# A change to a kernel

A Trainium2 kernel in Tile. Each change is traced through the code before it is run; then its result is given, and at the end why.

## The inputs

From the reference program:

~~~python
D_MODEL = 1024
BATCH = 1
SEQ = 512
DEPTH = 2
N_A = DEPTH // 2
N_B = DEPTH - N_A
DIFF_HEADS = 8
DIFF_HEAD_DIM = 64
DIFF_V_DIM = 2 * DIFF_HEAD_DIM
DIFF_QK_WIDTH = DIFF_HEADS * 2 * DIFF_HEAD_DIM
DIFF_V_WIDTH = DIFF_HEADS * DIFF_V_DIM
MLA_HEADS = 8
MLA_NOPE = 128
MLA_ROPE = 64
MLA_V = 128
Q_LORA = 384
KV_LORA = 256
D_FF = 4 * D_MODEL
ROPE_THETA = 10000.0
EPS = 1e-6
SUBLN_EPS = 1e-5
Q_BLOCK = 128
kernel_name = "yoco_diffattn_mla_hybrid"
_drawn_inputs = setup_inputs
def setup_inputs(seed: int = 0) -> dict:
    key = jax.random.key(seed)
    ks = jax.random.split(key, 24)
    return {
        "x": jax.random.normal(ks[0], (BATCH, SEQ, D_MODEL), jnp.float32),
        "attn_norm_g": _g(ks[1], (DEPTH, D_MODEL)),
        "w_qkv_a": _w(ks[2], (N_A, D_MODEL, 2 * DIFF_QK_WIDTH + DIFF_V_WIDTH), D_MODEL),
        "lambda_q1": 0.1 * jax.random.normal(ks[3], (N_A, DIFF_HEAD_DIM), jnp.float32),
        "lambda_k1": 0.1 * jax.random.normal(ks[4], (N_A, DIFF_HEAD_DIM), jnp.float32),
        "lambda_q2": 0.1 * jax.random.normal(ks[5], (N_A, DIFF_HEAD_DIM), jnp.float32),
        "lambda_k2": 0.1 * jax.random.normal(ks[6], (N_A, DIFF_HEAD_DIM), jnp.float32),
        "subln_g": _g(ks[7], (N_A, DIFF_V_DIM)),
        "w_o_a": _w(ks[8], (N_A, DIFF_V_WIDTH, D_MODEL), DIFF_V_WIDTH),
        "kv_in_norm_g": _g(ks[9], (D_MODEL,)),
        "w_dkv": _w(ks[10], (D_MODEL, KV_LORA + MLA_ROPE), D_MODEL),
        "kv_norm_g": _g(ks[11], (KV_LORA,)),
        "w_ukv": _w(ks[12], (KV_LORA, MLA_HEADS * (MLA_NOPE + MLA_V)), KV_LORA),
        "w_dq": _w(ks[13], (N_B, D_MODEL, Q_LORA), D_MODEL),
        "q_norm_g": _g(ks[14], (N_B, Q_LORA)),
        "w_uq": _w(ks[15], (N_B, Q_LORA, MLA_HEADS * (MLA_NOPE + MLA_ROPE)), Q_LORA),
        "w_o_b": _w(ks[16], (N_B, MLA_HEADS * MLA_V, D_MODEL), MLA_HEADS * MLA_V),
        "mlp_norm_g": _g(ks[17], (DEPTH, D_MODEL)),
        "w_up": _w(ks[18], (DEPTH, D_MODEL, D_FF), D_MODEL),
        "w_down": _w(ks[19], (DEPTH, D_FF, D_MODEL), D_FF),
        "final_norm_g": _g(ks[20], (D_MODEL,)),
    }
def setup_inputs(seed=0):
    import zlib
    import numpy as np
    out = dict(_drawn_inputs(seed))
    spreads = {}
    factors = {'lambda_q1': 2.863,
     'lambda_q2': 8.0,
     'subln_g': 3.788,
     'kv_in_norm_g': 8.0,
     'kv_norm_g': 8.0,
     'q_norm_g': 8.0,
     'mlp_norm_g': 2.678,
     'final_norm_g': 2.941}
    for name, (base, spread) in spreads.items():
        noise = np.random.default_rng([zlib.crc32(name.encode()), seed]).standard_normal(out[name].shape)
        drawn = base * np.exp(spread * noise) if base else spread * noise
        out[name] = __import__('jax').numpy.asarray(drawn.astype(out[name].dtype))
    for name, factor in factors.items():
        out[name] = (out[name] * factor).astype(out[name].dtype)
    return out
~~~

## The kernel

This version passes the check below.

~~~python
import math
from contextlib import ExitStack
import numpy as np
import concourse.bass as bass
import concourse.tile as tile
from concourse import mybir
from concourse._compat import with_exitstack
F32 = mybir.dt.float32
F32R = mybir.dt.float32r
AF = mybir.ActivationFunctionType
ALU = mybir.AluOpType
P = 128
T = 512
NT = T // P
D = 1024
KD = D // P
DFF = 4096
NH = 8
HD = 64
EPS = 1e-6
SUBLN_EPS = 1e-5
LAMBDA_INIT = 0.8 - 0.6 * math.exp(-0.3 * 0)
SCALE_A = HD ** -0.5
SCALE_B = (128 + 64) ** -0.5
MASKED = -1e30
KEY_RESTS = 4
G_ATTN_A, G_ATTN_B, G_MLP_A, G_MLP_B, G_KVIN, G_KV, G_Q, G_SUB = 0, 8, 16, 24, 32, 40, 42, 45
G_ROWS = 46
class Engines:
    class Ordered:
        def __init__(self, owner, engine):
            self.owner, self.engine = owner, engine
        def __getattr__(self, name):
            op = getattr(self.engine, name)
            if not (self.owner.loads_kept if name == "dma_start" else self.owner.kept):
                return op
            def call(*args, **kw):
                return self.owner.tc.keep_in_program_order(op(*args, **kw))
            return call
    def __init__(self, tc):
        self.tc, self.kept, self.loads_kept = tc, False, False
        self.vector, self.scalar, self.tensor, self.gpsimd, self.sync = (
            self.Ordered(self, e) for e in (tc.nc.vector, tc.nc.scalar, tc.nc.tensor, tc.nc.gpsimd, tc.nc.sync))
class Weights:
    RAW, DEPTH = 4, 3
    def __init__(self, nc, pool, size):
        self.nc, self.pool, self.size = nc, pool, size
        self.specs, self.raws, self.parts = [], [], []
        self.taken = self.split = 0
        self.eng = nc.vector
    def add(self, name, shape, loads, beside=False, outs=None, eng=None):
        self.specs.append((name, shape, loads, beside, outs, eng or self.eng))
        return len(self.specs) - 1
    def tile(self, dt, name, tag, shape, bufs):
        n = shape[1] * shape[2]
        assert n <= self.size, (name, shape)
        t = self.pool.tile([P, self.size], dt, name=name, tag=tag, bufs=bufs)
        return t[:, :n].rearrange("p (a b) -> p a b", b=shape[2])
    def load(self, upto, queue=None):
        while len(self.raws) < min(upto, len(self.specs)):
            name, shape, loads, *_ = self.specs[len(self.raws)]
            raw = self.tile(F32, name + "r", "raw", shape, self.RAW)
            for to, src in loads:
                (queue or self.nc.sync).dma_start(raw[to], src)
            self.raws.append(raw)
    def prep_h(self, upto):
        while len(self.parts) < min(upto, len(self.specs)):
            n = len(self.parts)
            self.load(n + 1)
            name, shape, _, beside, outs, eng = self.specs[n]
            h = self.tile(F32R, name + "h", "wh", (P, shape[1], shape[2] * (2 if beside else 1)), self.DEPTH)
            l = h if beside else self.tile(F32R, name + "l", "wl", shape, self.DEPTH)
            for d, v in outs or [(lambda t: t[:, :, :shape[2]], lambda t: t)]:
                self.nc.scalar.copy(d(h), v(self.raws[n]))
            self.parts.append((h, l))
    def prep(self, upto):
        self.prep_h(upto)
        while self.split < min(upto, len(self.specs)):
            n = self.split
            name, shape, _, beside, outs, eng = self.specs[n]
            h, l = self.parts[n]
            to = l[:, :, shape[2]:] if beside else l
            for d, v in outs or [(lambda t: t[:, :, :shape[2]], lambda t: t)]:
                eng.tensor_sub(d(to), v(self.raws[n]), d(h).bitcast(F32))
            self.raws[n] = None
            self.split += 1
            self.load(n + 1 + self.RAW)
    def get(self, n):
        assert n == self.taken, (n, self.taken, self.specs[n][0])
        self.taken += 1
        self.prep(n + 1)
        got, self.parts[n] = self.parts[n], None
        return got
    def ahead(self):
        self.prep(self.taken + 1)
class Filler:
    def __init__(self, jobs):
        self.gen = self.chain(jobs)
        self.left = sum(c for c, _ in jobs)
        self.debt = 0.0
    @staticmethod
    def chain(jobs):
        for _, job in jobs:
            yield from job()
    def pull(self, us):
        self.debt += us
        while self.debt > 0:
            c = next(self.gen, None)
            if c is None:
                self.left = self.debt = 0.0
                return
            self.debt -= c
            self.left -= c
    def drain(self):
        self.pull(1e9)
class Later:
    def __init__(self):
        self.now, self.count, self.due = 0.0, 0, []
    def add(self, us, fn):
        self.count += 1
        self.due.append((self.now + us, self.count, fn))
        self.due.sort(key=lambda d: d[:2])
    def spent(self, us):
        self.now += us
        while self.due and self.due[0][0] <= self.now:
            self.due.pop(0)[2]()
    def flush(self):
        while self.due:
            self.due.pop(0)[2]()
class Weave:
    def __init__(self, later):
        self.active, self.later, self.fill = [], later, None
    def tick(self, share, fill):
        n = max(1, len(self.active))
        for t in list(self.active):
            if next(t, StopIteration) is StopIteration:
                self.active.remove(t)
            else:
                fill.pull(share / n)
        if not self.active:
            fill.pull(share)
    def run(self, tasks, per, fill, marks):
        total, n = fill.left, 0
        self.fill = fill
        while n < len(tasks) * per or self.active:
            if n % per == 0 and n < len(tasks) * per:
                self.active.insert(0, tasks[n // per])
            (n0, us0), (n1, us1) = next(((p, q) for p, q in zip(marks, marks[1:]) if n < q[0]), (marks[-1],) * 2)
            target = us1 if n1 == n0 else us0 + (us1 - us0) * (n + 1 - n0) / (n1 - n0)
            self.tick(max(0.0, target - (total - fill.left)), fill)
            n += 1
        fill.drain()
    def need(self, there):
        while not there():
            if self.fill.left > 0:
                self.fill.pull(3 * PASS * 512)
            else:
                self.later.flush()
def side(jobs, task, every):
    fill = Filler(jobs)
    while next(task, StopIteration) is not StopIteration:
        fill.pull(every)
    fill.drain()
ALL = slice(None)
UNIT = 1152
PASS = 0.000422
POOL, DVE = (lambda nc: nc.gpsimd), (lambda nc: nc.vector)
SPACE = 0.5
OUT_US = (2.3, 2.6)
ROPE_US = (7, 9.0)
AT_TABLES = 3.5
AT_B = (6.5, 10.0)
AT_U = (19.0, 22.0)
AT_C = (29.0, 30.5)
ROPE_E = (DVE, DVE)
W_E = DVE
FIRST_E = ()
FIRST_BE = ()
LAT_E = (DVE, DVE)
KV_TAGS = ("tr", "s")
V0_TAGS = ("o", "s")
QR_TAG = "tr"
OP_TAGS = ("acc", "s", "acc", "s", "acc")
FIRST_A, FIRST_B = 8.0, 6.0
LAG_A = (2, 1, 2, 2)
LAG_B = (1, 1, 2, 2)
LAG_N = (2, 2, 4, 1)
MARKS_A = ((0, 8.0), (56, 104.0), (76, 128.0))
MARKS_B = ((0, 3.0), (24, 22.5), (36, 36.2), (48, 38.0), (70, 54.0))
ORDER_A = (1, 2, 4, 3, 9, 5, 10, 6, 11, 7)
@with_exitstack
def trunk(ctx: ExitStack, tc: tile.TileContext, io: dict, out: bass.AP):
    nc = Engines(tc)
    PSUM = bass.MemoryType.PSUM
    const = ctx.enter_context(tc.tile_pool(name="const", bufs=1))
    wp = ctx.enter_context(tc.tile_pool(name="wp", bufs=1))
    ap = ctx.enter_context(tc.tile_pool(name="ap", bufs=1))
    ps = ctx.enter_context(tc.tile_pool(name="ps", bufs=1, space=PSUM))
    NBIG = 43
    BANKS = {"acc": 3, "s": 2, "tr": 2, "o": 1}
    def big(name, dt=F32):
        return ap.tile([P, T], dt, name=name, tag="big", bufs=NBIG)
    def small(name, n=8):
        return ap.tile([P, n], F32, name=name, tag="small", bufs=48)
    def bank(name, tag):
        return ps.tile([P, T], F32, name=name, tag=tag, bufs=BANKS[tag])
    def xs_set(name):
        t = [[ap.tile([P, 4, T], F32R, name=f"{name}{n}{m}", tag="xs", bufs=4) for m in "hl"] for n in range(2)]
        return t, [tuple(t[c // 4][m][:, c % 4, :] for m in range(2)) for c in range(KD)]
    W = Weights(nc, wp, UNIT)
    later = Later()
    weave = Weave(later)
    def w_view(w, c0, n, k0, nk):
        return w.rearrange("(k p) m -> p k m", p=P)[:, k0:k0 + nk, c0:c0 + n]
    def w_unit(w, c0, n, k0, nk, name, **kw):
        return W.add(name, (P, nk, n), [((ALL,), w_view(w, c0, n, k0, nk))], **kw)
    turned = [(lambda t: t.rearrange("p k (m j z) -> p (k m) j z", z=2, j=HD // 2),
               lambda t: t.rearrange("p k (m z j) -> p (k m) j z", z=2, j=HD // 2))]
    def w_units(w, c0, n, name, k0=0, nk=KD, step=4, **kw):
        return [(w_unit(w, c0, n, k, min(step, k0 + nk - k), f"{name}_{k}", **kw), k - k0, min(step, k0 + nk - k))
                for k in range(k0, k0 + nk, step)]
    def rsqrt_cols(dst, ms, eps, scale=None):
        n = ms.shape[1]
        e = small("rs_e", n)
        if scale is None:
            nc.vector.tensor_scalar_add(e, ms, eps)
        else:
            nc.vector.tensor_scalar(e, ms, scale, eps, op0=ALU.mult, op1=ALU.add)
        nc.gpsimd.tensor_tensor(dst, e, mhalf.to_broadcast([P, n]), op=ALU.pow)
    def transposes(dst, src_of, n=NT):
        for i in range(n):
            nc.tensor.transpose(dst[:, i * P:(i + 1) * P], src_of(i), ident)
    def row_ps(cols, name):
        dst = bank(name + "_ps", "tr")
        transposes(dst, lambda i: cols[:, i:i + 1].to_broadcast([P, P]))
        return dst
    def split_into(h, l, src, scale=None):
        if scale is None:
            nc.scalar.copy(h, src)
            nc.vector.tensor_sub(l, src, h.bitcast(F32))
        else:
            nc.scalar.activation(h, src, AF.Copy, scale=scale)
            nc.vector.scalar_tensor_tensor(l, src, scale, h.bitcast(F32), op0=ALU.mult, op1=ALU.subtract)
    def split(src, name, scale=None, tiles=None):
        h, l = tiles or (big(name + "h", F32R), big(name + "l", F32R))
        split_into(h, l, src, scale)
        return h, l
    def mm3(dst, a, b, start, stop):
        (ah, al), (bh, bl) = a, b
        nc.tensor.matmul(dst, ah, bh, start=start, stop=False)
        nc.tensor.matmul(dst, ah, bl, start=False, stop=False)
        nc.tensor.matmul(dst, al, bh, start=False, stop=stop)
        us = 3 * PASS * max(256, dst.shape[-1])
        later.spent(us)
        return us
    def sub(pair, *idx):
        return tuple(t[idx] for t in pair)
    def square_sum(src, accum, first, eng=POOL):
        if first:
            nc.scalar.activation(accum, src, AF.Square)
        else:
            sq = big("sq")
            nc.scalar.activation(sq, src, AF.Square)
            eng(nc).tensor_add(accum, accum, sq)
    def col_sums(src, dst, name):
        d = bank(name + "ps", "tr")
        for i in range(NT):
            nc.tensor.matmul(d[:, 2 * i:2 * i + 2], src[:, i * P:(i + 1) * P], ones[:, 0:2].bitcast(F32),
                             start=True, stop=True)
        nc.vector.tensor_copy(dst, d[:, 0:2 * NT:2])
    def project(units, xs, name, done, n_m=2):
        nk = sum(n for _, _, n in units)
        def job():
            dsts = [bank(f"{name}_{m}", "acc") for m in range(n_m)]
            for u, k0, n in units:
                w = W.get(u)
                for m in range(n_m):
                    for k in range(n):
                        yield mm3(dsts[m], sub(w, ALL, k, slice(m * P, (m + 1) * P)), xs[k0 + k],
                                  k0 + k == 0, k0 + k == nk - 1)
                        if m == k == 0:
                            W.ahead()
                    if k0 + n == nk:
                        done(m, dsts[m])
        return nk * n_m * 3 * PASS * T, job
    def values(units, wsel, xs, nk, rcol, got, name, tags=("acc", "acc")):
        def job(ws=None):
            if ws is None:
                ws = [(W.get(u), k0, n) for u, k0, n in units]
            for pr in range(2):
                vh, vl = big(f"{name}vh{pr}", F32R), big(f"{name}vl{pr}", F32R)
                dst = bank(f"{name}vps{pr}", tags[pr])
                for ii in range(2):
                    tok = slice((2 * pr + ii) * P, (2 * pr + ii + 1) * P)
                    for w, k0, n in ws:
                        for k in range(n):
                            yield mm3(dst[:, ii * 256:(ii + 1) * 256], sub(xs[k0 + k], ALL, tok),
                                      wsel(w, k), k0 + k == 0, k0 + k == nk - 1)
                for ii in range(2):
                    def part(ii=ii, dst=dst, vh=vh, vl=vl, pr=pr):
                        cols = slice(ii * 256, (ii + 1) * 256)
                        split_into(vh[:, cols], vl[:, cols], dst[:, cols],
                                   None if rcol is None else rcol[:, 2 * pr + ii:2 * pr + ii + 1])
                    later.add(ii * SPACE, part)
                later.add(SPACE, lambda vh=vh, vl=vl: got.append((vh, vl)))
                W.ahead()
        return nk * NT * 3 * PASS * 256, job
    def v_of(got):
        return lambda hh: lambda j: sub(got[j // 2], ALL, slice((j % 2) * 256 + hh * P, (j % 2) * 256 + (hh + 1) * P))
    def out_proj(w, heads, h0, n, finish, name, tags=("acc",)):
        step = 2
        units = [w_unit(w, m * P, step * P, h0, n, f"{name}w{h0}{m}") for m in range(0, KD, step)]
        def job():
            for at, u in enumerate(units):
                wu = W.get(u)
                for m in range(step):
                    c = step * at + m
                    dst = bank(f"{name}{h0}{c}", tags[c % len(tags)])
                    for k in range(n):
                        yield mm3(dst, sub(wu, ALL, k, slice(m * P, (m + 1) * P)), heads[h0 + k], k == 0, k == n - 1)
                        if m == k == 0:
                            W.ahead()
                    nc.vector.tensor_add(res[:, c, :], dst, res[:, c, :])
                    if finish is not None:
                        finish(c)
        return n * KD * 3 * PASS * T, job
    HALVES = (slice(0, HD), slice(HD, P))
    key_heads, keys_read = [], set()
    key_rests = [[const.tile([P, T], F32R, name=f"krest{n}{c}") for c in range(2)] for n in range(KEY_RESTS)]
    for pair in key_rests:
        for c in range(2):
            nc.gpsimd.memset(pair[c][HALVES[1 - c], :].bitcast(F32), 0.0)
    def stack_q(t, name):
        got = [big(f"{name}s{c}", F32R) for c in range(2)]
        def step(c):
            own, other, s = HALVES[c], HALVES[1 - c], got[c]
            nc.scalar.copy(s[own, :], t[own, :])
            nc.vector.tensor_sub(s[other, :], t[own, :], s[own, :].bitcast(F32))
        return got, [lambda: step(0), lambda: step(1)]
    def stack_k(t, name):
        at, old = len(key_heads), key_heads[-len(key_rests):]
        assert at < len(key_rests) or old[0] in keys_read, "the slot's last keys are still to be read"
        got = [[big(f"{name}d{c}", F32R) for c in range(2)], key_rests[at % len(key_rests)]]
        key_heads.append(int(name[1:]))
        def step(c):
            own, other = HALVES[c], HALVES[1 - c]
            s, rest = got[0][c], got[1][c]
            nc.scalar.copy(s[own, :], t[own, :])
            nc.scalar.copy(s[other, :], t[own, :])
            nc.vector.tensor_sub(rest[own, :], t[own, :], s[own, :].bitcast(F32))
        return got, [lambda: step(0), lambda: step(1)]
    def plain(t, name):
        h, l = big(name + "h", F32R), big(name + "l", F32R)
        return (h, l), [lambda: split_into(h, l, t)]
    def mm2(dst, q, k, rest, tok, n, start):
        nc.tensor.matmul(dst, q[:, tok], k[:, :n], start=start, stop=False)
        nc.tensor.matmul(dst, q[:, tok], rest[:, :n], start=False, stop=True)
        later.spent(2 * PASS * max(256, n))
    def rope(src, tabs, got, name, parts=plain):
        cosr, sinr = tabs
        t, sw = big(name + "t"), big(name + "sw")
        def turn():
            ROPE_E[0](nc).tensor_mul(sw, sw, sinr)
        later.add(0, lambda: nc.vector.stream_shuffle(sw, src, [r ^ 1 for r in range(32)]))
        later.add(SPACE, lambda: nc.vector.tensor_mul(t, src, cosr))
        later.add(2 * SPACE, turn)
        later.add(ROPE_US[0], lambda: ROPE_E[1](nc).tensor_add(t, t, sw))
        def done():
            pair, steps = parts(t, name)
            for n, step in enumerate(steps + [lambda: got.append(pair)]):
                later.add(min(n, len(steps) - 1) * SPACE, step)
        later.add(ROPE_US[1], done)
    def tables(rb, name):
        cosr, sinr = big(name + "c"), big(name + "s")
        nc.vector.tensor_mul(cosr, cos0, rb)
        nc.vector.tensor_mul(sinr, sin0, rb)
        return cosr, sinr
    def wait(ticks):
        for _ in range(ticks):
            yield
    def softmax_parts(s, i, scale, total, name):
        n = P * (i + 1)
        st = small(name + "st", 1)
        sm = big(name + "sm")
        nc.vector.tensor_tensor_reduce(
            sm[:, :n], s[:, :n], mask[:, T - n:], -scale, 3e38, ALU.add, ALU.min, st)
        nc.scalar.activation(sm[:, :n], sm[:, :n], AF.Exp, bias=st, scale=-1.0, accum_out=total)
        return sm
    class Head:
        def __init__(self, name, at, quarter, hh):
            self.name, self.at, self.quarter, self.hh = name, at, quarter, hh
            self.o = self.a = None
    def attend(hd, a, i, lag):
        name, gq, ii = hd.name, i // 2, i % 2
        if ii == 0:
            hd.a = [ap.tile([P, 4, 2 * P], F32R, name=f"{name}at{n}{gq}", tag=f"at{n}", bufs=2) for n in "hl"]
        ath, atl = hd.a
        tr = bank(f"{name}tr{i}", "tr")
        transposes(tr, lambda j: a[:, j * P:(j + 1) * P], i + 1)
        cols = (ALL, slice(0, i + 1), slice(ii * P, (ii + 1) * P))
        src = tr[:, :(i + 1) * P].rearrange("p (j q) -> p j q", q=P)
        nc.scalar.copy(ath[cols], src)
        nc.vector.tensor_sub(atl[cols], src, ath[cols].bitcast(F32))
        if ii == 0:
            return
        yield from wait(lag)
        if gq == 0:
            hd.o = bank(name + "o", "o")
        weave.need(lambda: len(hd.quarter.v) == 2)
        vs = hd.quarter.vs(hd.hh)
        for j in range(i + 1):
            lo = P if j == i else 0
            mm3(hd.o[:, gq * 2 * P + lo:(gq + 1) * 2 * P], vs(j), (ath[:, j, lo:], atl[:, j, lo:]), j == 0, j == i)
    def task_a(hd, i, heads):
        name, n, tok = hd.name, P * (i + 1), slice(i * P, (i + 1) * P)
        qt = hd.quarter
        weave.need(lambda: len(qt.qs) > hd.hh and len(qt.ks) > hd.hh)
        q, k = qt.qs[hd.hh], qt.ks[hd.hh]
        if i == 0:
            hd.z = small(name + "z", 4)
        z0, z1 = hd.z[:, i:i + 1], small(name + "z1", 1)
        got = []
        for c in range(2):
            s = bank(f"{name}s{i}{c}", "s")
            mm2(s[:, :n], q[c], k[0][c], k[1][c], tok, n, True)
            got.append(softmax_parts(s, i, SCALE_A, (z0, z1)[c], f"{name}{i}{c}"))
        if i == NT - 1:
            keys_read.add(hd.at)
        yield from wait(LAG_A[1])
        p0, p1 = got
        f = small(name + "f", 1)
        nc.vector.reciprocal(f, z1)
        nc.vector.tensor_scalar(f, f, z0, nlam, op0=ALU.mult, op1=ALU.mult)
        nc.vector.scalar_tensor_tensor(p0[:, :n], p1[:, :n], f, p0[:, :n], op0=ALU.mult, op1=ALU.add)
        yield from wait(LAG_A[2])
        yield from attend(hd, p0, i, LAG_A[3])
        if i < NT - 1:
            return
        yield from wait(LAG_N[0])
        osb = big(name + "osb")
        nc.scalar.copy(osb, hd.o)
        yield from wait(LAG_N[1])
        otok = bank(name + "otok", "tr")
        transposes(otok, lambda j: osb[:, j * P:(j + 1) * P])
        ss, r = small(name + "ss", 4), small(name + "r", 4)
        junk = big(name + "junk")
        for j in range(NT):
            cols = slice(j * P, (j + 1) * P)
            nc.scalar.activation(junk[:, cols], otok[:, cols], AF.Square, accum_out=ss[:, j:j + 1])
        e = small(name + "e", 4)
        nc.vector.scalar_tensor_tensor(e, hd.z, SUBLN_EPS, hd.z, op0=ALU.mult, op1=ALU.mult)
        nc.vector.scalar_tensor_tensor(e, ss, 1.0 / P, e, op0=ALU.mult, op1=ALU.add)
        nc.gpsimd.tensor_tensor(r, e, mhalf.to_broadcast([P, 4]), op=ALU.pow)
        yield from wait(LAG_N[2] + LAG_N[3])
        rbo = row_ps(r, name + "rb")
        nc.vector.scalar_tensor_tensor(osb, osb, gsub, rbo, op0=ALU.mult, op1=ALU.mult)
        heads[hd.at] = split(osb, name + "on")
    def task_b(hd, i, heads):
        name, n, tok = hd.name, P * (i + 1), slice(i * P, (i + 1) * P)
        qt = hd.quarter
        weave.need(lambda: len(qt.qs) > hd.hh and len(qt.ks) > hd.hh and qt.qr and krs)
        s = bank(f"{name}s{i}", "s")
        mm3(s[:, :n], sub(qt.qs[hd.hh], ALL, tok), sub(qt.ks[hd.hh], ALL, slice(0, n)), True, False)
        mm2(s[:, :n], qt.qr[0][hd.hh], *krs[0], tok, n, False)
        tot, rcp = small(name + "tot", 1), small(name + "rc", 1)
        p = softmax_parts(s, i, SCALE_B, tot, f"{name}{i}")
        yield from wait(LAG_B[1])
        nc.vector.reciprocal(rcp, tot)
        nc.vector.tensor_scalar_mul(p[:, :n], p[:, :n], rcp)
        yield from wait(LAG_B[2])
        yield from attend(hd, p, i, LAG_B[3])
        if i == NT - 1:
            yield from wait(LAG_N[0])
            heads[hd.at] = split(hd.o, name + "on")
    w_qkv = io["w_qkv_a"].rearrange("o d m -> (o d) m")
    w_oa = io["w_o_a"].rearrange("o d m -> (o d) m")
    w_dkv, w_ukv = io["w_dkv"], io["w_ukv"]
    w_dq = io["w_dq"].rearrange("o d m -> (o d) m")
    w_uq = io["w_uq"].rearrange("o d m -> (o d) m")
    w_ob = io["w_o_b"].rearrange("o d m -> (o d) m")
    class Quarter:
        def __init__(self):
            self.qs, self.ks, self.v = [], [], []
            self.vs = v_of(self.v)
            self.qr = []
    xs_a, xs_m0, xs_q, xs_kv, xs_m1 = [], [], [], [], []
    rt, heads_a, heads_b = [], [None] * NH, [None] * NH
    r0 = small("r0", 4)
    def v_job(qt):
        pieces = [(lambda t, k=k: t[:, k:k + 2, :256],) * 2 for k in (0, 2)] if qt == 0 else None
        return values(w_units(w_qkv, 2 * D + 256 * qt, 256, f"wv{qt}", outs=pieces), lambda w, k: sub(w, ALL, k),
                      xs_a, KD, r0, quarters_a[qt].v, f"va{qt}")
    def qk_jobs(h):
        q = quarters_a[h // 2]
        return [project(w_units(w_qkv, at + P * h, P, f"w{nm}{h}", step=KD, outs=turned), xs_a, f"{nm}{h}",
                        lambda m, dst, nm=nm, got=got, parts=parts: rope(dst, rt, got, f"{nm}{h}", parts), n_m=1)
                for at, nm, got, parts in ((0, "q", q.qs, stack_q), (D, "k", q.ks, stack_k))]
    def split_for(xm, gi, ssq):
        def finish(c):
            split_into(*xm[c], res[:, c, :], g(gi + c))
            square_sum(res[:, c, :], ssq[0], c == 0)
        return finish
    ssq_m0, ssq_b, ssq_m1 = [], [], []
    W.eng = W_E(nc)
    quarters_a = [Quarter() for _ in range(4)]
    first_a = [v_job(0)]
    first_a += qk_jobs(0)
    fill_a = []
    for n in ORDER_A:
        fill_a += qk_jobs(n) if n < NH else [v_job(n - NH)]
    for u, e in enumerate(FIRST_E):
        W.specs[u] = W.specs[u][:-1] + (e(nc),)
    fill_a.append(out_proj(w_oa, heads_a, 0, 4, None, "oa"))
    W.eng = nc.vector
    last_a = [out_proj(w_oa, heads_a, 4, 4, split_for(xs_m0, G_MLP_A, ssq_m0), "oa", OP_TAGS)]
    r2b = []
    def hidden(w_up, xs, half, hid, name):
        def done(m, dst):
            a = big(name + "a")
            nc.scalar.activation(a, dst, AF.Relu)
            nc.vector.tensor_mul(a, dst, a)
            hid.append(split(a, name + "h", tiles=key_rests[len(hid)] if len(hid) < len(key_rests) else None))
        return [project(w_units(w_up, half * 2048 + mp * 256, 256, f"{name}u{half}{mp}"), xs, f"{name}u{half}{mp}", done)
                for mp in range(8)]
    def down_features(w_dn, hid, half, finish, name):
        def done(mp, m, dst):
            c = 2 * mp + m
            t = big(name + "t")
            nc.vector.tensor_mul(t, dst, r2b[0])
            (nc.gpsimd if half == 0 else nc.vector).tensor_add(res[:, c, :], res[:, c, :], t)
            if finish is not None:
                finish(c)
        return [project(w_units(w_dn, mp * 256, 256, f"{name}d{half}{mp}", k0=16 * half, nk=16), hid, f"{name}d{half}{mp}",
                        lambda m, dst, mp=mp: done(mp, m, dst)) for mp in range(4)]
    def finish_b(c):
        split_into(*xs_q[c], res[:, c, :], g(G_ATTN_B + c))
        xs_kv.append(split(res[:, c, :], f"xkv{c}", g(G_KVIN + c)))
        square_sum(res[:, c, :], ssq_b[0], c == 0)
    hid0 = [[], []]
    up0, down0 = [None, None], [None, None]
    for half in range(2):
        up0[half] = hidden(io["w_up"][0], xs_m0, half, hid0[half], "m0")
        down0[half] = down_features(io["w_down"][0], hid0[half], half, finish_b if half else None, "m0")
    us, cs, raw_u, raw_c = [], [], [], []
    spare_pairs = list(key_rests)
    ssq_u, ssq_c = [], []
    krs, tkq = [], {}
    def raw_latent(to, gains, ssq):
        def done(m, dst):
            t = big(f"lat{gains}{m}")
            nc.scalar.activation(t, dst, AF.Copy, scale=g(gains + m))
            to.append(t)
            square_sum(dst, ssq[0], m == 0, LAT_E[1])
        return done
    dq = project(w_units(w_dq, 0, 384, "wdq", step=3), xs_q, "dq", raw_latent(raw_u, G_Q, ssq_u), n_m=3)
    dkv = project(w_units(w_dkv, 0, 256, "wdkv"), xs_kv, "dkv", raw_latent(raw_c, G_KV, ssq_c))
    kr_u = w_unit(w_dkv, 256, HD, 0, KD, "wkr", beside=True,
                  outs=[(lambda t: t[:, :, :HD].rearrange("p k (j z) -> p k j z", z=2),
                         lambda t: t.rearrange("p k (z j) -> p k j z", z=2))])
    def kr_done(dst):
        lo, kr = big("krlo"), big("kr")
        nc.scalar.copy(lo[0:HD, :], dst[HD:P, :])
        nc.vector.tensor_add(kr[0:HD, :], dst[0:HD, :], lo[0:HD, :])
        nc.scalar.copy(kr[HD:P, :], kr[0:HD, :])
        rope(kr, tkq["k"], krs, "kr")
    def kr_job():
        w, _ = W.get(kr_u)
        dst = bank("kr_ps", "acc")
        for k in range(KD):
            xh, xl = xs_kv[k]
            if k:
                nc.tensor.matmul(dst[0:HD, :], w[:, k, 0:HD], xl, start=False, stop=False)
            nc.tensor.matmul(dst, w[:, k, :], xh, start=k == 0, stop=k == KD - 1)
            if k == 0:
                nc.tensor.matmul(dst[0:HD, :], w[:, k, 0:HD], xl, start=False, stop=False)
            later.spent(2 * PASS * T)
            yield 2 * PASS * T
            if k == 0:
                W.ahead()
        kr_done(dst)
    krj = (2 * KD * PASS * T, kr_job)
    def kvq_jobs(qt):
        q = Quarter()
        def pairs(w, k, at):
            return sub(w, ALL, k, slice(at, at + P))
        def heads_mul(kind, units, sel, xin, nk, got, nm):
            def job():
                w = W.get(units)
                for hh in range(2):
                    dst = bank(f"{nm}{qt}{hh}", KV_TAGS[hh % len(KV_TAGS)] if qt == 0 else "acc")
                    for k in range(nk):
                        yield mm3(dst, pairs(w, k, sel(hh)), xin[k], k == 0, k == nk - 1)
                    if hh == 0:
                        W.ahead()
                    got.append(split(dst, f"{nm}{qt}{hh}"))
                if kind == "q":
                    dst = bank(f"qr{qt}", QR_TAG if qt == 0 else "acc")
                    for k in range(nk):
                        yield mm3(dst, pairs(w, k, 2 * P), xin[k], k == 0, k == nk - 1)
                    rope(dst, (cos0, sin0), q.qr, f"qr{qt}", stack_q)
                else:
                    w4 = tuple(t.rearrange("p k (h m) -> p k h m", h=2) for t in w)
                    _, v = values(None, lambda w, k: sub(w, ALL, k, ALL, slice(P, 2 * P)), xin, nk, None, q.v, f"vb{qt}", V0_TAGS if qt == 0 else ("acc", "acc"))
                    yield from v([(w4, 0, nk)])
            return (2 * nk + (nk if kind == "q" else nk * 2)) * 3 * PASS * T, job
        outs = [
            (lambda t: t[:, :, 0:2 * P].rearrange("p k (h m) -> p k h m", h=2),
             lambda t: t.rearrange("p k (h m) -> p k h m", h=2)[:, :, :, 0:P]),
        ] + [
            (lambda t, h=h: t[:, :, 2 * P + h * HD:2 * P + (h + 1) * HD].rearrange("p k (j z) -> p k j z", z=2),
             lambda t, h=h: t[:, :, h * (P + HD) + P:(h + 1) * (P + HD)].rearrange("p k (z j) -> p k j z", z=2))
            for h in range(2)
        ]
        uq = w_unit(w_uq, 384 * qt, 384, 0, 3, f"wuq{qt}", outs=outs)
        ukv = w_unit(w_ukv, 512 * qt, 512, 0, 2, f"wukv{qt}")
        return q, [heads_mul("q", uq, lambda hh: hh * P, us, 3, q.qs, "qn"),
                   heads_mul("kv", ukv, lambda hh: hh * 2 * P, cs, 2, q.ks, "kn")]
    W.eng = W_E(nc)
    quarters_b, fill_b = [], []
    n_first_b = len(W.specs)
    q, first_b = kvq_jobs(0)
    quarters_b.append(q)
    for qt in range(3):
        q, js = kvq_jobs(qt + 1)
        quarters_b.append(q)
        fill_b += js
    for u, e in enumerate(FIRST_BE):
        W.specs[n_first_b + u] = W.specs[n_first_b + u][:-1] + (e(nc),)
    fill_b.append(out_proj(w_ob, heads_b, 0, 4, None, "ob"))
    W.eng = nc.vector
    last_b = [out_proj(w_ob, heads_b, 4, 4, split_for(xs_m1, G_MLP_B, ssq_m1), "ob", OP_TAGS)]
    hid1 = [[], []]
    r2c = small("r2c", 4)
    rtok = []
    fss = const.tile([P, NT, 2], F32, name="fss")
    fr = const.tile([P, NT], F32, name="fr")
    out_d = out.rearrange("o (i p) d -> (o i) p d", p=P)
    def down_tokens(w_dn, hid, half, fc, last):
        units = [(w_unit(w_dn, fc * T, T, 16 * half + k, 2, f"m1d{half}{fc}_{k}"), k) for k in range(0, 16, 2)]
        tags = ("s", "s", "tr", "tr") if (half + fc) % 2 else ("acc", "acc", "acc", "o")
        late = 2 if last else 0
        def job():
            dsts = [bank(f"m1d{half}{fc}{i}", t) for i, t in enumerate(tags)]
            def mul(i, w, k):
                for kk in range(2):
                    yield mm3(dsts[i], sub(hid[k + kk], ALL, slice(i * P, (i + 1) * P)), sub(w, ALL, kk),
                              k + kk == 0, k + kk == 15)
            for u, k in units[:8 - late]:
                w = W.get(u)
                for i in range(NT):
                    yield from mul(i, w, k)
                    if i == 1:
                        W.ahead()
                    if k == 14:
                        token_done(i, dsts[i], half, fc)
            ws = [(W.get(u), k) for u, k in units[8 - late:]]
            for i in range(NT if late else 0):
                for w, k in ws:
                    yield from mul(i, w, k)
                token_done(i, dsts[i], half, fc)
        return 16 * NT * 3 * PASS * T, job
    def token_done(i, dst, half, fc):
        t = rtok[i][fc]
        nc.vector.scalar_tensor_tensor(t, dst, r2c[:, i:i + 1], t, op0=ALU.mult, op1=ALU.add)
        if half == 0:
            return
        junk = big("fjunk")
        nc.scalar.activation(junk, t, AF.Square, accum_out=fss[:, i, fc:fc + 1])
        if fc == 0:
            nc.gpsimd.tensor_mul(t, t, gfin[0][:, :T])
            nc.vector.tensor_scalar(fss[:, i, 0:1], fss[:, i, 0:1], 1.0 / D, EPS, op0=ALU.mult, op1=ALU.add)
            return
        e, f = small("fe", 1), fr[:, i:i + 1]
        nc.vector.tensor_scalar(e, fss[:, i, 1:2], 1.0 / D, fss[:, i, 0:1], op0=ALU.mult, op1=ALU.add)
        nc.gpsimd.tensor_tensor(f, e, mhalf, op=ALU.pow)
        def out_first():
            o0 = rtok[i][0]
            nc.scalar.activation(o0, o0, AF.Copy, scale=f)
            nc.scalar.dma_start(out_d[i][:, :T], o0)
        def out_second():
            nc.vector.scalar_tensor_tensor(t, t, f, gfin[0][:, T:], op0=ALU.mult, op1=ALU.mult)
            nc.sync.dma_start(out_d[i][:, T:], t)
        later.add(OUT_US[0], out_first)
        later.add(OUT_US[1], out_second)
    up1, down1 = [None, None], [None, None]
    for half in range(2):
        up1[half] = hidden(io["w_up"][1], xs_m1, half, hid1[half], "m1")
        down1[half] = [down_tokens(io["w_down"][1], hid1[half], half, fc, half == 1 and fc == 1) for fc in range(2)]
    x_d = io["x"].rearrange("o (i p) d -> (o i) p d", p=P)
    xt = [[big(f"xt{i}{n}") for n in range(2)] for i in range(NT)]
    def load_x(i, eng):
        for n in range(2):
            eng.dma_start(xt[i][n], x_d[i][:, n * T:(n + 1) * T])
    ident = const.tile([P, P], F32, name="ident")
    gcol = const.tile([P, G_ROWS], F32, name="gcol")
    cos0 = const.tile([P, T], F32, name="cos0")
    sin0 = const.tile([P, T], F32, name="sin0")
    mask = const.tile([P, T], F32, name="mask")
    lam4 = const.tile([P, 4, HD], F32, name="lam4")
    gfin = []
    def gain_rows(eng, to, *names):
        at = 0
        for name, n in names:
            src = io[name]
            if len(src.shape) == 2:
                src = src.rearrange("l d -> (l d)")
            eng.dma_start(to[at:at + n, :], src.rearrange("(r p) -> r p", p=P))
            at += n
    def gain_cols(rows, n, at):
        gps = bank(f"gps{at}", "o")
        nc.tensor.transpose(gps[:, :n], rows, ident[:n, :n])
        nc.scalar.copy(gcol[:, at:at + n], gps[:, :n])
    def g(i):
        return gcol[:, i:i + 1]
    grow_attn = const.tile([16, P], F32, name="grow_attn")
    grow_rest = const.tile([G_ROWS - 16, P], F32, name="grow_rest")
    nc.loads_kept = True
    load_x(0, nc.sync)
    W.load(1)
    nc.scalar.dma_start(ident, io["c_ident"])
    gain_rows(nc.scalar, grow_attn, ("attn_norm_g", 16))
    def more_loads():
        held = const.tile([1, 1], F32, name="held")
        nc.sync.dma_start(held, gcol[0:1, 0:1])
        W.load(2, nc.scalar)
        for i in range(1, NT):
            load_x(i, nc.sync)
        W.load(4)
        nc.sync.dma_start(cos0, io["c_cos"])
        nc.sync.dma_start(sin0, io["c_sin"])
        gain_rows(nc.sync, grow_rest, ("mlp_norm_g", 16), ("kv_in_norm_g", 8), ("kv_norm_g", 2), ("q_norm_g", 3),
                  ("subln_g", 1))
        nc.loads_kept = False
    def late_loads():
        nc.sync.dma_start(mask, io["c_mask"])
        for n, name in enumerate(("lambda_q1", "lambda_k1", "lambda_q2", "lambda_k2")):
            nc.sync.dma_start(lam4[:, n, :], io[name].broadcast_to([P, HD]))
    mhalf = const.tile([P, 1], F32, name="mhalf")
    nc.kept = True
    nc.vector.memset(mhalf, -0.5)
    ones = const.tile([P, P], F32R, name="ones")
    nc.vector.memset(ones.bitcast(F32), 1.0)
    lexp = const.tile([P, 2], F32, name="lexp")
    nc.scalar.activation(lexp[:, 0:1], mhalf, AF.Exp)
    gain_cols(grow_attn, 16, G_ATTN_A)
    more_loads()
    res = const.tile([P, KD, T], F32, name="res")
    xa, pairs_a = xs_set("xa")
    xs_a += pairs_a
    ss0 = small("ss0", 8)
    def turn_x(i):
        tok = slice(i * P, (i + 1) * P)
        trs = [bank(f"xT{i}{n}", "s" if i % 2 else "tr") for n in range(2)]
        for n in range(2):
            transposes(trs[n], lambda c: xt[i][n][:, c * P:(c + 1) * P])
        yield
        tr4 = [t.rearrange("p (c q) -> p c q", q=P) for t in trs]
        x4 = [big(f"x32{i}{n}").rearrange("p (c q) -> p c q", q=P) for n in range(2)]
        for n in range(2):
            gains = gcol[:, G_ATTN_A + 4 * n:G_ATTN_A + 4 * n + 4]
            nc.vector.tensor_mul(x4[n], tr4[n], gains.unsqueeze(2).to_broadcast([P, 4, P]))
        for n in range(2):
            h, l = xa[n]
            nc.scalar.copy(h[:, :, tok], x4[n])
            nc.vector.tensor_sub(l[:, :, tok], x4[n], h[:, :, tok].bitcast(F32))
            if i == 0:
                W.prep(1)
        yield
        for n in range(2):
            nc.scalar.copy(res[:, 4 * n:4 * n + 4, tok], tr4[n])
        yield
    def sum_x(i):
        junk = big(f"junk{i}")
        for n in range(2):
            nc.scalar.activation(junk, xt[i][n], AF.Square, accum_out=ss0[:, 2 * i + n:2 * i + n + 1])
        if i % 2:
            ms = small("ms0", 2)
            nc.vector.tensor_add(ms, ss0[:, 2 * i - 2:2 * i + 2:2], ss0[:, 2 * i - 1:2 * i + 2:2])
            rsqrt_cols(r0[:, i - 1:i + 1], ms, EPS, 1.0 / D)
    fill = Filler(first_a)
    v_tile = first_a[0][0] / NT
    turns = [turn_x(i) for i in range(NT)]
    for i in range(NT):
        next(turns[i])
        next(turns[i])
        if i == 0:
            fill.pull(0.45 * v_tile)
            late_loads()
        next(turns[i])
        if i:
            fill.pull((0.5 if i == 1 else 1.0) * v_tile)
            sum_x(i - 1)
    W.prep(3)
    sum_x(NT - 1)
    gain_cols(grow_rest, G_ROWS - 16, 16)
    lprod = const.tile([P, 2, HD], F32, name="lprod")
    lsum = const.tile([P, 2], F32, name="lsum")
    nc.vector.tensor_mul(lprod, lam4[:, 0::2, :], lam4[:, 1::2, :])
    nc.vector.reduce_sum(lsum, lprod, axis=mybir.AxisListType.X)
    nc.scalar.activation(lexp, lsum, AF.Exp)
    nlam = const.tile([P, 1], F32, name="nlam")
    nc.vector.tensor_sub(nlam, lexp[:, 1:2], lexp[:, 0:1])
    nc.vector.tensor_scalar_add(nlam, nlam, -LAMBDA_INIT)
    gsub = const.tile([P, 1], F32, name="gsub")
    nc.vector.tensor_scalar_mul(gsub, g(G_SUB), 1.0 - LAMBDA_INIT)
    fill.pull(v_tile)
    nc.kept = False
    fill.pull(AT_TABLES)
    rt += tables(row_ps(r0, "rb0"), "ta")
    fill.drain()
    tasks = [task_a(hd, i, heads_a) for hd in (Head(f"a{h}", h, quarters_a[h // 2], h % 2) for h in range(NH))
             for i in range(NT)]
    fill = Filler(fill_a)
    fill.pull(FIRST_A)
    weave.run(tasks, LAG_A[0], fill, MARKS_A)
    _, pairs_m = xs_set("xm")
    xs_m0 += pairs_m
    ssq_m0.append(big("ssq_m0"))
    Filler(last_a).drain()
    def mlp_scale(ssq, r2, name):
        ssc, r = small(name + "ssc", 4), small(name + "r", 4)
        col_sums(ssq, ssc, name + "cs")
        rsqrt_cols(r, ssc, EPS, 1.0 / D)
        nc.vector.tensor_mul(r2, r, r)
        yield
    def scale0():
        yield
        pair = split(ssq_m0[0], "m0cs")
        yield
        sums = bank("m0sums", "tr")
        for n, part in enumerate(pair):
            nc.tensor.matmul(sums, ones, part, start=n == 0, stop=n == 1)
        t = big("m0r2b")
        nc.vector.tensor_scalar(t, sums, 1.0 / D, EPS, op0=ALU.mult, op1=ALU.add)
        nc.vector.reciprocal(t, t)
        r2b.append(t)
    side(up0[0], scale0(), 10.0)
    Filler(down0[0] + up0[1]).drain()
    _, pairs_q = xs_set("xq")
    xs_q += pairs_q
    ssq_b.append(big("ssq_b"))
    Filler(down0[1]).drain()
    rB, r2B = small("rB", 4), small("r2B", 4)
    ssq_u.append(big("ssq_u"))
    ssq_c.append(big("ssq_c"))
    def scale_b():
        s = small("bssc", 4)
        col_sums(ssq_b[0], s, "csb")
        rsqrt_cols(rB, s, EPS, 1.0 / D)
        nc.vector.tensor_mul(r2B, rB, rB)
        yield
        tkq["k"] = tables(row_ps(rB, "rbB"), "tk")
    def latent(raw, to, ssq, n, name):
        t, r = small(name + "s", 4), small(name + "r", 4)
        col_sums(ssq[0], t, name + "cs")
        nc.vector.tensor_mul(t, t, r2B)
        rsqrt_cols(r, t, EPS, 1.0 / n)
        nc.vector.tensor_mul(r, r, rB)
        yield
        row = big(name + "rbs")
        nc.scalar.copy(row, row_ps(r, name + "rb"))
        for m, x in enumerate(raw):
            LAT_E[0](nc).tensor_mul(x, x, row)
            to.append(split(x, f"{name}{m}", tiles=spare_pairs.pop(0) if spare_pairs else None))
    def stages(gen, *at):
        for us in at:
            later.add(us, lambda: next(gen, None))
    stages(scale_b(), *AT_B)
    stages(latent(raw_u, us, ssq_u, 384, "lq"), *AT_U)
    stages(latent(raw_c, cs, ssq_c, 256, "lc"), *AT_C)
    Filler([dq, dkv, krj] + first_b).drain()
    tasks = [task_b(hd, i, heads_b) for hd in (Head(f"b{h}", h, quarters_b[h // 2], h % 2) for h in range(NH))
             for i in range(NT)]
    fill = Filler(fill_b)
    fill.pull(FIRST_B)
    weave.run(tasks, LAG_B[0], fill, MARKS_B)
    _, pairs_m = xs_set("xn")
    xs_m1 += pairs_m
    ssq_m1.append(big("ssq_m1"))
    Filler(last_b).drain()
    def scale1():
        yield
        yield from mlp_scale(ssq_m1[0], r2c, "m1")
        for i in range(NT):
            rtok.append([big(f"rt{i}{n}") for n in range(2)])
            for n in range(2):
                tr = bank(f"rT{i}{n}", "tr")
                transposes(tr, lambda c: res[:, 4 * n + c, i * P:(i + 1) * P])
                nc.scalar.copy(rtok[i][n], tr)
                yield
    side(up1[0], scale1(), 4.0)
    gfin.append(ap.tile([P, D], F32, name="gfin", tag="atl", bufs=2))
    nc.sync.dma_start(gfin[0], io["final_norm_g"].rearrange("(o d) -> o d", o=1).broadcast_to([P, D]))
    Filler(down1[0] + up1[1] + down1[1][:1]).drain()
    nc.kept = True
    Filler(down1[1][1:]).drain()
    later.flush()
_INS = [
    "x", "attn_norm_g", "w_qkv_a", "lambda_q1", "lambda_k1", "lambda_q2", "lambda_k2", "subln_g", "w_o_a",
    "kv_in_norm_g", "w_dkv", "kv_norm_g", "w_ukv", "w_dq", "q_norm_g", "w_uq", "w_o_b",
    "mlp_norm_g", "w_up", "w_down", "final_norm_g",
]
def _constants():
    f = np.float32
    pos = np.arange(T, dtype=f)
    inv = (f(10000.0) ** (-np.arange(0, HD, 2, dtype=f) / f(HD))).astype(f)
    ang = (pos[:, None] * inv[None, :]).astype(f)
    cos, sin = np.cos(ang).astype(f).T, np.sin(ang).astype(f).T
    mask = np.zeros((P, T), f)
    mask[:, T - P:] = np.where(np.arange(P)[None, :] <= np.arange(P)[:, None], f(0), f(MASKED))
    return {
        "c_ident": np.eye(P, dtype=f),
        "c_cos": np.ascontiguousarray(np.tile(np.repeat(cos, 2, axis=0), (2, 1))),
        "c_sin": np.ascontiguousarray(np.tile(np.stack([-sin, sin], axis=1).reshape(HD, T), (2, 1))),
        "c_mask": mask,
    }
def kernel(**inputs):
    import concourse.bacc as bacc
    from concourse.bass_utils import run_bass_kernel_spmd
    nc = bacc.Bacc("TRN2", target_bir_lowering=False, num_devices=1, dynamic_dma_scratch_size=1024)
    arrays, io = {}, {}
    given = {n: np.ascontiguousarray(inputs[n]) for n in _INS}
    given.update(_constants())
    for name, a in given.items():
        arrays[f"in_{name}"] = a
        io[name] = nc.dram_tensor(f"in_{name}", a.shape, mybir.dt.from_np(a.dtype), kind="ExternalInput").ap()
    out = nc.dram_tensor("out", (1, T, D), F32, kind="ExternalOutput").ap()
    with tile.TileContext(nc) as tc:
        trunk(tc, io, out)
    r = run_bass_kernel_spmd(nc, [arrays], core_ids=[0])
    return r.results[0]["out"]
~~~

## The check

Each version is built for the chip and then run in the instruction-level simulator with its race detector on. The run must end, and the outputs must be finite and agree with the reference within bounds. A version can fail by a data race, a semaphore race, a deadlock, NaN or inf, wrong values, a read of memory that it has not written, or a refusal by the build. The simulator fills memory that was never written with NaN and refuses most reads of bytes that still belong to an earlier tile. Tile gives a tile its slot at its first write; tiles of one tag take their slots in the order in which the code first writes them, while other ready work may be reordered; a deadlock over slots is found when the kernel is built.

## Change 1, to the kernel above

~~~diff
--- before.py
+++ after.py
@@ -787,11 +787,14 @@
             fill.pull(0.45 * v_tile)
             late_loads()
         next(turns[i])
-        if i:
-            fill.pull((0.5 if i == 1 else 1.0) * v_tile)
-            sum_x(i - 1)
+        if i == 1:
+            fill.pull(0.55 * v_tile)
+        elif i == 2:
+            fill.pull(1.0 * v_tile)
     W.prep(3)
-    sum_x(NT - 1)
+    for i in range(NT):
+        sum_x(i)
+    fill.pull(v_tile)
     gain_cols(grow_rest, G_ROWS - 16, 16)
     lprod = const.tile([P, 2, HD], F32, name="lprod")
     lsum = const.tile([P, 2], F32, name="lsum")
~~~

### Trace

1. The diff, in order.
 - Loop over `turns`: the pulls become 0.45, 0.55, 1.0 and none, in units of `v_tile`. The `sum_x(i - 1)` calls leave the loop. This touches `fill`, the `acc` banks and `r0`.
 - After `W.prep(3)`: `sum_x(0..3)` run together, followed by a new `fill.pull(v_tile)`. This touches `junk` (tag big), `ss0`, `ms0` and `r0`.

2. Who writes and reads `r0`? `r0 = small("r0", 4)` is written only by `rsqrt_cols(r0[:, i - 1:i + 1], ...)` inside `sum_x` for odd i. `v_job(0)` passes it as `rcol`. `part` reads `rcol[:, 2 * pr + ii:...]` as the `scale` of a ScalarE activation and then of a VectorE operation. `part` is queued only after 16 `mm3` of pair 0 have yielded, when the generator is resumed a 17th time. The 17th `mm3` calls `later.spent(0.324)`, which fires the entry due at now + 0. The entries due at +0.5 stay queued.

3. Original margin: 0.45 + 0.5 + 1.0 = 1.95 tiles of 8 `mm3`, or 15.6, rounded up to 16 pulls. Then `sum_x(1)` writes `r0[:, 0:2]`. The 17th resumption comes later.

4. New count: 0.45 + 0.55 + 1.0 = 2.0 tiles, nominally 16 pulls exactly. `pull` loops `while self.debt > 0`, so does rounding leave debt at zero or above it? Unit u = 2^-54.
 - PASS is 7784525999105431 × 2^-64. 3·PASS rounds to 5838394499329073 × 2^-62, so each yield is C = 5838394499329073 u.
 - The job total uses 96·PASS·256, which rounds to exactly 32C; `v_tile` = 8C = 46707155994632584 u.

5. First pull, 0.45·v_tile: the product rounds to 21018220197584664 (grid 4u). Subtracting C with ties to even gives 15179825698255592, 9341431198926520, 3503036699597447, −2335357799731626. Four yields.

6. Second pull, 0.55·v_tile: the product is 25688935797047924. Added to the debt it is 23353577997316298, a tie that rounds to 23353577997316296, which is 4C + 4. Subtracting: 17515183497987224, 11676788998658152, 5838394499329079, then 6. Since 6u > 0, a further yield is taken, nine in all. Debt is −5838394499329067. The ninth `mm3` reads token block 1, already turned at i = 1, so it is harmless.

7. Third pull, 8C: the sum 40868761495303517 rounds on grid 8 to 40868761495303520. Subtracting C: 35030366995974448, 29191972496645376, 23353577997316304, 17515183497987232, 11676788998658160, 5838394499329087, then 14. That is yield 16, and debt is 14u > 0, so `next` is called a 17th time.

8. The 17th resumption, at i = 2, adds both `part` entries, calls `W.ahead()`, takes the second `acc` bank and issues an `mm3` on token block 2, which `turn_x(2)` has written. `later.spent` then fires `part` with ii = 0: `nc.scalar.activation(h, src, AF.Copy, scale=scale)` with `r0[:, 0:1]`. No `sum_x` has been called yet. Tile's dependencies follow the traced order, so the later `rsqrt_cols` cannot supply this read; it would merely be ordered behind it. `r0` has had no first write, hence no slot or contents.

9. Remaining places.
 - Could the held `xt` tiles exhaust tag big? Eight `xt`, at most eight `x32`, four junk and four value tiles make 24, below 43.
 - `rt`: pulls reach four tiles, then 3.5 us. The q projection needs 8 × 0.648 = 5.19 us before `done` calls `rope`, so `tables` come first.
 - The `acc` tag has three banks for two value pairs and q0; this closes.
 - `r0` columns 2 and 3 are read only after all the sums.

10. The Trainium skill's ScalarE page lets ACTIVATE take a per-partition pointer scale, so the operand form itself is legal; the contents are what is missing. The order is fixed by build-time arithmetic and does not depend on scheduling. The expected first failure is the read of `r0[:, 0:1]` before any write. A NaN in the values would be only its consequence, and a build complaint would concern the same read.

Verdict before the run: it reads memory that it has not written, or goes out of bounds (chance of passing: 5 in 100).

### Result

The version read memory that it had not written, or went out of bounds.

~~~text
RuntimeError: Attempt to read data for sbuf tensor r0_83 (id: 14) accessed memory that's uninitialized
~~~

## Trying a fix

Step 8 found this fault: the uninitialized `r0_83` is `r0`, whose columns 0:1 `part` reads as `scale` on the 17th resumption. Steps 6 and 7 trace that to `0.55 * v_tile`. This repair keeps the three pulls below two tiles, stopping at 16 yields.

~~~diff
--- before.py
+++ after.py
@@ -789,5 +789,5 @@
         next(turns[i])
         if i == 1:
-            fill.pull(0.55 * v_tile)
+            fill.pull(0.5 * v_tile)
         elif i == 2:
             fill.pull(1.0 * v_tile)
~~~

The pulls total 1.95 tiles, so 4, 4 and 8 yields leave a debt near -0.4 of a yield, far beyond rounding. All four `sum_x` calls then precede resumption 17. The next two pulls reach 24 and 32 yields; `AT_TABLES` adds six of the eight of q0, so `rt` is still filled before `rope`. The remaining risk is the batched sums' effect on slots, but 24 tiles of tag `big` fit in 43. Chance of passing: 91 in 100.

The patched version passed the check.

The pass confirms that 16 yields before the sums are safe and that the batched sums and the later pulls fit; it was not run on a chip. The patch cures the fault: the first `part` now follows the write of its columns. It gives up the change's 0.05 tile in the second pull. Calling `sum_x(0)` and `sum_x(1)` before the third pull would be another place to mend, untested.

## Why change 1 failed

A read must follow its writer in the order in which the code issues them; the rule comes from the code and the message. Before the change, the pulls made 15.6 yields, rounded up to sixteen, and `sum_x(1)` wrote `r0[:, 0:2]` ahead of the next resumption. A chip would be harmed too (not run): the scale would be whatever bytes lay there.

The trace in hindsight. The trace's forecast was right, and by the real cause. Steps 4 to 8 decided it: they followed the debt in units of 2^-54 to "14u > 0, so `next` is called a 17th time", and then to the first `part`. Recounted, 4 + 5 + 7 yields make 16 with 14u left over, and the two ties to even in the first pull and the three in the second come out as written.

The result settles the rounding doubt: had the debt ended at zero or below, all sums would have come before the first `part`. Step 8's "hence no slot" stays open, since the message shows only uninitialised bytes of a named tensor. The clearances in step 9 agree with the patched version.

To carry over. When a change moves the writer of a deferred operand past generator pulls, count the yields with the loop's own `> 0` test. A budget that lands exactly on a boundary needs the floating-point remainder worked out, since one extra resumption can queue the reader.
